# A change to a kernel

A Trainium2 kernel in Tile. Each change is traced through the code before it is run; then its result is given, and at the end why.

## The reference

~~~python
import math
import jax, jax.numpy as jnp
from jax import lax
import numpy as np
D_MODEL = 1024
BATCH = 1
SEQ = 512
DEPTH = 1
D_MIX = D_MODEL
D_A = D_MIX // 2
D_B = D_MIX // 2
BLK = 128
A_HEADS = 4
A_HD = D_A // A_HEADS
HEAD_DIM = 64
N_HEADS = D_B // HEAD_DIM
N_KV = 2
GQA = N_HEADS // N_KV
WINDOW = 128
NUM_BUCKETS = 32
MAX_DIST = 128
D_IN = 2 * D_A + D_B + 2 * N_KV * HEAD_DIM
N_GROUPS = 4
E_PER_GROUP = 8
N_EXPERTS = N_GROUPS * E_PER_GROUP
TOP_K = 2
D_FF_E = 256
PLE_DIM = 256
EPS = 1e-6
kernel_name = "hymba_gmlp_swa_hmoe_layer"
def rmsnorm(x, g):
    x32 = x.astype(jnp.float32)
    y = x32 * lax.rsqrt(jnp.mean(x32 * x32, axis=-1, keepdims=True) + EPS)
    return (y * g.astype(jnp.float32)).astype(x.dtype)
def layernorm(x, g, b):
    x32 = x.astype(jnp.float32)
    mu = jnp.mean(x32, axis=-1, keepdims=True)
    var = jnp.mean(jnp.square(x32 - mu), axis=-1, keepdims=True)
    y = (x32 - mu) * lax.rsqrt(var + EPS)
    return (y * g.astype(jnp.float32) + b.astype(jnp.float32)).astype(x.dtype)
def t5_bucket(rel):
    n = NUM_BUCKETS // 2
    max_exact = n // 2
    ret = jnp.where(rel > 0, n, 0)
    a = jnp.abs(rel)
    large = max_exact + (jnp.log(jnp.maximum(a, 1).astype(jnp.float32) / max_exact)
                         / math.log(MAX_DIST / max_exact) * (n - max_exact)).astype(jnp.int32)
    large = jnp.minimum(large, n - 1)
    return ret + jnp.where(a < max_exact, a, large)
def gmlp_group(u, v, ln_g, ln_b, w_s, b_s):
    B, S, _ = v.shape
    nc = S // BLK
    v = layernorm(v, ln_g, ln_b).reshape(B, nc, BLK, A_HEADS, A_HD)
    sv = jnp.einsum("hij,bcjhd->bcihd", w_s, v) + b_s.T[:, :, None]
    return u * sv.reshape(B, S, D_A)
def band(t):
    B, S = t.shape[:2]
    nb = S // BLK
    tp = jnp.pad(t, ((0, 0), (BLK, BLK), (0, 0), (0, 0)))
    tb = tp.reshape(B, nb + 2, BLK, N_KV, HEAD_DIM)
    return jnp.concatenate([tb[:, :-2], tb[:, 1:-1], tb[:, 2:]], axis=2)
def windowed_gqa(q, k, v, sink, bias_table):
    B, S, _ = q.shape
    nb = S // BLK
    q = q.reshape(B, nb, BLK, N_KV, GQA, HEAD_DIM)
    kb = band(k.reshape(B, S, N_KV, HEAD_DIM))
    vb = band(v.reshape(B, S, N_KV, HEAD_DIM))
    s = jnp.einsum("bnqkgd,bnjkd->bnkgqj", q, kb).astype(jnp.float32) * (HEAD_DIM ** -0.5)
    i = jnp.arange(BLK, dtype=jnp.int32)[:, None]
    j = jnp.arange(3 * BLK, dtype=jnp.int32)[None, :]
    rel = j - BLK - i
    bias = bias_table.astype(jnp.float32)[t5_bucket(rel)]
    bias = jnp.transpose(bias, (2, 0, 1)).reshape(N_KV, GQA, BLK, 3 * BLK)
    kpos = jnp.arange(nb, dtype=jnp.int32)[:, None, None] * BLK - BLK + j[None]
    valid = (jnp.abs(rel)[None] <= WINDOW) & (kpos >= 0) & (kpos < S)
    s = jnp.where(valid[None, :, None, None], s + bias, -1e30)
    sk = sink.astype(jnp.float32).reshape(N_KV, GQA, 1, 1)
    m = jnp.maximum(jnp.max(s, axis=-1, keepdims=True), sk)
    e = jnp.exp(s - m)
    denom = jnp.sum(e, axis=-1, keepdims=True) + jnp.exp(sk - m)
    pr = (e / denom).astype(vb.dtype)
    o = jnp.einsum("bnkgqj,bnjkd->bnqkgd", pr, vb)
    return o.reshape(B, S, N_HEADS * HEAD_DIM)
def hier_moe(xt, w_rg, b_rg, w_re, b_re, w_gate, w_up, w_down):
    T = xt.shape[0]
    rows = jnp.arange(T)
    pg = jax.nn.softmax((xt @ w_rg + b_rg).astype(jnp.float32), axis=-1)
    g_idx = jnp.argmax(pg, axis=-1)
    pg_top = pg[rows, g_idx]
    le = (xt @ w_re + b_re).astype(jnp.float32).reshape(T, N_GROUPS, E_PER_GROUP)
    pe = jax.nn.softmax(le[rows, g_idx], axis=-1)
    top_v, top_i = lax.top_k(pe, TOP_K)
    w = pg_top[:, None] * top_v / jnp.sum(top_v, axis=-1, keepdims=True)
    eidx = g_idx[:, None] * E_PER_GROUP + top_i
    comb = jnp.zeros((T, N_EXPERTS), jnp.float32).at[rows[:, None], eidx].add(w).astype(xt.dtype)
    y = jnp.zeros_like(xt)
    for e in range(N_EXPERTS):
        hdn = jax.nn.silu(xt @ w_gate[e]) * (xt @ w_up[e])
        y = y + comb[:, e:e + 1] * (hdn @ w_down[e])
    return y
def setup_inputs(seed: int = 0) -> dict:
    key = jax.random.key(seed)
    ks = jax.random.split(key, 32)
    def nrm(k, shape, scale):
        return jax.random.normal(k, shape, jnp.float32) * scale
    def gain(k, shape):
        return 1.0 + nrm(k, shape, 0.02)
    L = DEPTH
    return {
        "x": nrm(ks[0], (BATCH, SEQ, D_MODEL), 1.0),
        "p": nrm(ks[1], (DEPTH, BATCH, SEQ, PLE_DIM), 1.0),
        "rel_bias": nrm(ks[2], (NUM_BUCKETS, N_HEADS), 0.5),
        "g_mix": gain(ks[3], (L, D_MODEL)),
        "w_in": nrm(ks[4], (L, D_MODEL, D_IN), D_MODEL ** -0.5),
        "ln_v_g": gain(ks[5], (L, D_A)),
        "ln_v_b": nrm(ks[6], (L, D_A), 0.02),
        "w_spatial": nrm(ks[7], (L, A_HEADS, BLK, BLK), BLK ** -0.5),
        "b_spatial": 1.0 + nrm(ks[8], (L, A_HEADS, BLK), 0.1),
        "sink": nrm(ks[9], (L, N_HEADS), 0.5),
        "g_out_grp": gain(ks[10], (L, D_MIX)),
        "w_out": nrm(ks[11], (L, D_MIX, D_MODEL), D_MIX ** -0.5),
        "g_ffn": gain(ks[12], (L, D_MODEL)),
        "w_router_group": nrm(ks[13], (L, D_MODEL, N_GROUPS), D_MODEL ** -0.5),
        "b_router_group": nrm(ks[14], (L, N_GROUPS), 0.01),
        "w_router_expert": nrm(ks[15], (L, D_MODEL, N_EXPERTS), D_MODEL ** -0.5),
        "b_router_expert": nrm(ks[16], (L, N_EXPERTS), 0.01),
        "w_gate_e": nrm(ks[17], (L, N_EXPERTS, D_MODEL, D_FF_E), D_MODEL ** -0.5),
        "w_up_e": nrm(ks[18], (L, N_EXPERTS, D_MODEL, D_FF_E), D_MODEL ** -0.5),
        "w_down_e": nrm(ks[19], (L, N_EXPERTS, D_FF_E, D_MODEL), D_FF_E ** -0.5),
        "w_ple_proj": nrm(ks[20], (L, PLE_DIM, D_MODEL), PLE_DIM ** -0.5),
        "g_ple": gain(ks[21], (L, D_MODEL)),
        "w_ple_gate": nrm(ks[22], (L, D_MODEL, D_MODEL), D_MODEL ** -0.5),
        "b_ple_gate": nrm(ks[23], (L, D_MODEL), 0.02),
        "g_final": gain(ks[24], (D_MODEL,)),
    }
def reference(x, p, rel_bias, g_mix, w_in, ln_v_g, ln_v_b, w_spatial, b_spatial, sink,
              g_out_grp, w_out, g_ffn, w_router_group, b_router_group, w_router_expert,
              b_router_expert, w_gate_e, w_up_e, w_down_e, w_ple_proj, g_ple, w_ple_gate,
              b_ple_gate, g_final):
    B, S, D = x.shape
    h = x
    c0, c1, c2 = D_A, 2 * D_A, 2 * D_A + D_B
    c3 = c2 + N_KV * HEAD_DIM
    for i in range(DEPTH):
        a = rmsnorm(h, g_mix[i])
        z = a @ w_in[i]
        uv = jax.nn.gelu(z[..., :c1])
        y_a = gmlp_group(uv[..., :c0], uv[..., c0:c1], ln_v_g[i], ln_v_b[i],
                         w_spatial[i], b_spatial[i])
        y_b = windowed_gqa(z[..., c1:c2], z[..., c2:c3], z[..., c3:], sink[i], rel_bias)
        y = jnp.concatenate([rmsnorm(y_a, g_out_grp[i, :D_A]),
                             rmsnorm(y_b, g_out_grp[i, D_A:])], axis=-1)
        h = h + y @ w_out[i]
        m = rmsnorm(h, g_ffn[i]).reshape(B * S, D)
        h = h + hier_moe(m, w_router_group[i], b_router_group[i], w_router_expert[i],
                         b_router_expert[i], w_gate_e[i], w_up_e[i], w_down_e[i]).reshape(B, S, D)
        gate = jax.nn.sigmoid((h @ w_ple_gate[i] + b_ple_gate[i]).astype(jnp.float32)).astype(h.dtype)
        h = h + gate * rmsnorm(p[i] @ w_ple_proj[i], g_ple[i])
    return rmsnorm(h, g_final)
_drawn_inputs = setup_inputs
def setup_inputs(seed=0):
    import zlib
    import numpy as np
    out = dict(_drawn_inputs(seed))
    spreads = {}
    factors = {'ln_v_g': 19.358,
     'ln_v_b': 16.063,
     'sink': 8.0,
     'g_out_grp': 9.385,
     'b_router_group': 33.845,
     'b_router_expert': 23.592,
     'g_ple': 146.283,
     'b_ple_gate': 64.0,
     'g_final': 23.073,
     'b_spatial': 3.998,
     'g_ffn': 7.487}
    for name, (base, spread) in spreads.items():
        noise = np.random.default_rng([zlib.crc32(name.encode()), seed]).standard_normal(out[name].shape)
        drawn = base * np.exp(spread * noise) if base else spread * noise
        out[name] = __import__('jax').numpy.asarray(drawn.astype(out[name].dtype))
    for name, factor in factors.items():
        out[name] = (out[name] * factor).astype(out[name].dtype)
    return out
~~~

## The kernel

This version passes the check below. Parts that the changes do not touch are left out, as marked.

~~~python
import math
from contextlib import ExitStack
import numpy as np
import concourse.bass as bass
import concourse.tile as tile
from concourse import mybir
from concourse._compat import with_exitstack
F32 = mybir.dt.float32
F32R = mybir.dt.float32r
BF = mybir.dt.bfloat16
I32 = mybir.dt.int32
AF = mybir.ActivationFunctionType
OP = mybir.AluOpType
AX = mybir.AxisListType
EPS = 1e-6
TEST = 0
NORM = 2
PTV = ()
WLO = ()
LAG = dict(TT=0, SS=0.03, VV=0.127, VT=0.5, ST=0.5, TS=0.4, TV=0.4, SG=0.18, GV=0.1)
LOG = []
OPS = []
RANK = 1, 2, 3, 0
RB = 2, 1, 4
DONE = (3, 6, 8, 10, 11, 13)
FETCH = (4, 6, 8, 10, 11, 12, 13, 15)
WORK = (7, 9, 10, 12, 13, 15)
SEL = ((1, 7), (2, 9), (3, 11), (4, 12), (5, 13), (5, 14), (6, 14), (7, 14), (6, 15), (7, 15), (6, 16), (7, 16))
P_AT = (5, 6, 7, 8, 9, 10, 11, 12)
SIZE = dict(a=2048, e=1024, b=2048, c=2048, d=1024, s0=6144, s1=6144,
            **{f"s{i}{h}": n for i in range(2, 7) for h, n in (("a", 4096), ("b", 2048))})
def flat(v):
    return v.rearrange("p a b -> p (a b)")
def f32(v):
    return v.bitcast(F32)
AP = bass.AP
class Plan:
    def __init__(self, nc):
        self.on, self.rank, self.ops, self.mem, self.gate, self.psum = False, 0, [], {}, set(), {}
        for name, engine in zip("VSGTY", (nc.vector, nc.scalar, nc.gpsimd, nc.tensor, nc.sync)):
            setattr(self, name, Recorder(self, name, engine))
    def cost(self, e, method, out, args, kw):
        n = out.free_size()
        if method == "dma_start":
            return 0.06, 1.1
        if e == "T":
            if method == "transpose":
                return 0.108, 0.2
            if args[-1].dtype != F32:
                return max(n / 2400, 0.03), 0.2
            return max(n / (1200 if out.shape[0] == 64 else 600), 0.14), 0.2
        columns = sum(isinstance(a, AP) and a.free_size() == 1 for a in (*args[2:], *kw.values()))
        if e == "S":
            return 0.08 + n / 1200 + 0.05 * columns + (0.09 if "accum_out" in kw else 0), 0.13
        if e == "G":
            return 0.15 + n / (1100 if method == "tensor_scalar" else 460 if method == "tensor_tensor" else 280), 0.15
        columns = 0 if method.startswith("tensor_tensor") or method == "bn_aggr" else sum(
            isinstance(a, AP) and a.free_size() == 1 for a in args[2:4 if method == "tensor_scalar" else 3])
        fast = method in ("tensor_scalar", "tensor_copy") and args[1].space != bass.MemoryType.PSUM
        n = max(n, args[1].free_size() if len(args) > 1 else 0)
        if method == "tensor_tensor_reduce":
            return 0.13 + n / 960, 0.13
        return 0.066 + n / (1920 if fast else 960) + 0.062 * columns, 0.13
    def note(self, e, method, call, args, kw):
        outs = [kw["out"] if "out" in kw else args[0]] + ([kw["accum_out"]] if "accum_out" in kw else [])
        ins = [a for a in (*args[("out" not in kw):], *[v for k, v in kw.items() if k not in ("out", "accum_out")])
               if isinstance(a, AP)]
        i, after = len(self.ops), set(self.gate)
        for a, writes in [(a, False) for a in ins] + [(a, True) for a in outs]:
            where = self.where(a)
            if where is None:
                continue
            place, box = where
            kept = []
            for j, b, w in self.mem.get(place, ()):
                hit = box[0] < b[1] and b[0] < box[1] and box[2] < b[3] and b[2] < box[3]
                if (hit and (w or writes) or b[4] != box[4]) and j != i:
                    after.add(j)
                covered = writes and box[0] <= b[0] and b[1] <= box[1] and box[2] <= b[2] and b[3] <= box[3]
                if not covered or j == i:
                    kept.append((j, b, w))
            self.mem[place] = kept + [(i, box, writes)]
            if e == "T" and writes:
                after.add(self.psum.get(place, i))
                self.psum[place] = i
        after.discard(i)
        first = outs[0]
        busy, late = self.cost(e, method, first, args, kw)
        size = 0
        if method == "dma_start":
            size = 4 * first.free_size() * first.shape[0] / 360e3
        self.ops.append((e, busy, late, size, after, self.rank, call, args, kw))
    @staticmethod
    def where(a):
        if a.space == bass.MemoryType.DRAM:
            return None
        dims = a.ap
        row, parts = dims[0]
        size = 2 if a.dtype == BF else 4
        c0 = a.offset % row * size
        c1 = c0 + (sum(d * (n - 1) for d, n in dims[1:]) + 1) * size
        p0 = a.offset // row
        name = a.tensor.source_name
        return name.split("_")[0] if name.split("_")[0] in SIZE else name, (p0, p0 + parts, c0, c1, name)
    def issue(self):
        self.log = LOG; OPS.extend(self.ops); ops, self.ops, self.mem, self.psum, self.on = self.ops, [], {}, {}, False
        left = [len(o[4]) for o in ops]
        then = [[] for _ in ops]
        for i, o in enumerate(ops):
            for j in o[4]:
                then[j].append(i)
        ready = {i: 0.0 for i, n in enumerate(left) if not n}
        when = [0.0] * len(ops)
        free = dict.fromkeys("VSGTYD", 0.0)
        while ready:
            best = min(ready, key=lambda i: (max(ready[i], free[ops[i][0]]), ops[i][5], i))
            e, busy, late, size, _, _, call, args, kw = ops[best]
            start = max(ready.pop(best), free[e])
            free[e] = start + busy
            done = start + busy
            if size:
                free["D"] = max(done + late, free["D"]) + size
                done, late = free["D"], 1.0
            for i in then[best]:
                lag = late if size else LAG.get(e + ops[i][0], 0.15)
                when[i] = max(when[i], done + lag)
                left[i] -= 1
                if not left[i]:
                    ready[i] = when[i]
            self.log.append((e, start, busy, best)); call(*args, **kw)
class Recorder:
    def __init__(self, plan, name, engine):
        self.plan, self.name, self.engine = plan, name, engine
    def __getattr__(self, method):
        call = getattr(self.engine, method)
        def note(*args, **kw):
            if self.plan.on:
                return self.plan.note(self.name, method, call, args, kw)
            return call(*args, **kw)
        return note
@with_exitstack
def layer(ctx, tc, I, out, dbg=None):
    nc = tc.nc
    plan = Plan(nc)
    V, S, G, T, Y = plan.V, plan.S, plan.G, plan.T, plan.Y
    pool = ctx.enter_context(tc.tile_pool(name="sb", bufs=1))
    pp = ctx.enter_context(tc.tile_pool(name="ps", bufs=1, space=bass.MemoryType.PSUM))
    dr = ctx.enter_context(tc.tile_pool(name="dr", bufs=1, space=bass.MemoryType.DRAM))
    bank = [pp.tile([128, 512], F32, name=f"bank{i}") for i in range(8)]
    h_dr = dr.tile([512, 1024], F32, name="h_dr")
    y_dr = dr.tile([2176, 1024], F32, name="y_dr")
    class Region:
        n = 0
        def __init__(self, place, dt=F32):
            Region.n += 1
            self.words = SIZE[place]
            self.t = pool.tile([128, self.words], dt, tag=place, name=f"{place}_{Region.n}")
            self.top = 0
        def __call__(self, n, *dims, dt=None):
            o = self.top
            self.top += n
            assert self.top <= self.words, (self.top, self.words)
            v = self.t[:, o:o + n]
            if dt is not None:
                v = v.bitcast(dt)
            if len(dims) == 2:
                v = v.rearrange("p (a b) -> p a b", a=dims[0], b=dims[1])
            return v
    cst = pool.tile([128, 800], F32, name="cst")
# ... lines 170 to 188 left out
    wr = pool.tile([128, 8, 36], F32, name="wr")
    tris = pool.tile([128, 128], BF, name="tris")
    oness = pool.tile([128, 128], BF, name="oness")
    small = pool.tile([128, 216], F32, name="small")
    gtmp = pool.tile([128, 512], F32, name="gtmp")
# ... lines 194 to 204 left out
    def st(n=1):
        o = stq[0]
        stq[0] += n
        assert stq[0] <= 216
        return small[:, o:o + n]
    def rsqrt(y, s, n, c, w, src=None):
        V.tensor_scalar(s, s if src is None else src, c, EPS, op0=OP.mult, op1=OP.add)
        V.tensor_scalar(y.bitcast(I32), s.bitcast(I32), -0.5, 1597463007.0, op0=OP.mult, op1=OP.add)
        V.tensor_scalar(s, s, -0.5, None, op0=OP.mult)
        for _ in range(3):
            if n == 1:
                V.tensor_scalar(w, y, y, s, op0=OP.mult, op1=OP.mult)
                V.tensor_scalar(y, w, 1.5, y, op0=OP.add, op1=OP.mult)
            else:
                V.tensor_tensor(w, y, y, op=OP.mult)
                V.tensor_tensor(w, w, s, op=OP.mult)
                V.scalar_tensor_tensor(y, w, 1.5, y, op0=OP.add, op1=OP.mult)
    def split(hi, lo, raw, g):
        S.activation(hi, raw, AF.Copy, scale=g)
        V.scalar_tensor_tensor(lo, raw, g, f32(hi), op0=OP.mult, op1=OP.subtract)
    def mm3(ps, lh, ll, rh, rl, first, last):
        T.matmul(ps, lh, rh, start=first, stop=False)
        T.matmul(ps, lh, rl, start=False, stop=False)
        T.matmul(ps, ll, rh, start=False, stop=last)
# ... lines 229 to 234 left out
    def load_raw(src, n):
        r = raw[nraw[0] % 4][:, 0:n]
        nraw[0] += 1
        Y.dma_start(r, src)
        return r
# ... lines 240 to 256 left out
        S.activation(r, r, AF.Square, accum_out=ss[:, t:t + 1])
# ... lines 258 to 284 left out
    plan.on = True
# ... lines 286 to 306 left out
    PT = [f5(512) for _ in range(3)]
# ... lines 308 to 315 left out
    def around(qb):
        return [b for b in (qb - 1, qb, qb + 1) if 0 <= b < 4]
# ... lines 318 to 366 left out
    def att_stats(qb):
        for g in range(4):
            T.matmul(bank[4][:, 500:501], sq[:, g * 128:(g + 1) * 128], onesf[:, 0:1], start=g == 0, stop=g == 3)
        V.tensor_copy(ssb[:, qb:qb + 1], bank[4][:, 500:501])
    bst = st(6)
    gl_ = st(16)
    def gelu(o, ps, t):
        r, c = rst[:, t:t + 1], math.sqrt(2.0 / math.pi)
        S.activation(gtmp, ps, AF.Square, scale=r)
        G.tensor_scalar(gtmp, gtmp, 0.044715 * c, c, op0=OP.mult, op1=OP.add)
        V.scalar_tensor_tensor(gtmp, ps, r, gtmp, op0=OP.mult, op1=OP.mult)
        S.activation(gtmp, gtmp, AF.Tanh)
        V.scalar_tensor_tensor(o, gtmp, 1.0, ps, op0=OP.add, op1=OP.mult)
# ... lines 380 to 384 left out
        plan.rank = RANK[3]
        gelu(v, b, t)
        plan.rank = RANK[1]
# ... lines 388 to 393 left out
    def gate_u(t, b):
        r, b = slice(t * 128, (t + 1) * 128), bank[b]
        for k in range(8):
            plan.rank = RANK[2]
            mm3(b, xhi[:, k, r], xlo[:, k, r], wuh_[k // 4][:, k % 4], wul[:, k], k == 0, k == 7)
        plan.rank = RANK[3]
        gelu(ub[t % 2], b, t)
    def spatial(t):
        plan.rank = RANK[1]
# ... lines 403 to 409 left out
        S.activation(v, u, AF.Square, accum_out=gl[:, 4:5])
# ... lines 411 to 413 left out
    def gated(t):
        u = ub[t % 2]
        for h in range(4):
            c = slice(h * 128, (h + 1) * 128)
            T.transpose(bank[2][:, c], u[:, c], ident)
        S.activation(yah[:, t], bank[2], AF.Copy)
        V.tensor_tensor(yal[:, t], bank[2], f32(yah[:, t]), op=OP.subtract)
    def tok(y, t, k):
        return y[:, t, k * 128:(k + 1) * 128]
    PW = {}
    wide = lambda v: flat(v).rearrange("p (a b) -> p a b", a=4, b=1024)
    def halves_of(k):
        return [(k, slice(n * 512, n * 512 + 512)) for n in range(2)]
# ... lines 427 to 439 left out
    def load_b():
        for k in range(4):
            r = PW["wraw"][:, k]
            Y.dma_start(r, I["wo"][:, 4 + k])
            for k, c in halves_of(k):
                S.activation(PW["wbh"][:, k, c], r[:, c], AF.Copy, scale=gout[:, 4 + k:5 + k])
                (G if k in WLO else V).scalar_tensor_tensor(PW["wbl"][:, k, c], r[:, c], gout[:, 4 + k:5 + k],
                                                            f32(PW["wbh"][:, k, c]), op0=OP.mult, op1=OP.subtract)
    def project_a(t):
        for n in range(2):
            c = slice(n * 512, n * 512 + 512)
            for k in range(4):
                mm3(bank[n], tok(yah, t, k), tok(yal, t, k), PW["wah"][:, k, c], PW["wal"][:, k, c], k == 0, k == 3)
            V.tensor_tensor(PW["h1"][t][:, c], bank[n], PW["h1"][t][:, c], op=OP.add)
    A = [(q, v) for q in range(4) for v in range(2)]
    def attend(i):
        plan.rank = RANK[0]
        scores(*A[i])
        values(*A[i])
        if i % 2:
            att_stats(i // 2)
    def side(f, *a):
        plan.rank = RANK[1]
        f(*a)
# ... lines 464 to 496 left out
    after = {e: next((x for x in order[i + 1:] if place[x] == place[e]), None) for i, e in enumerate(order)}
    WE, seated = {}, {}
    def seat(p):
        if p not in seated:
            seated[p] = [Region(q) for q in ([p] if p in SIZE else [p + "a", p + "b"])]
        for r in seated[p]:
            r.top = 0
        return seated[p][0], seated[p][-1]
    def load_expert(e, part, cuts=1, cut=0, pooled=False):
        if part == 0 and cut == 0:
            r, r_ = seat(place[e])
            WE[e] = r(4096, 8, 512), r_(2048, 2, 1024)
        w, src = flat(WE[e][part]), I[("wgu", "wdn")[part]]
        if e == "extra":
            G.indirect_dma_start(out=w, out_offset=None, in_=src.rearrange("e p f -> (e p) f"),
                                 in_offset=bass.IndirectOffsetOnAxis(ap=widx[:, 0:1], axis=0))
            return
        n = w.shape[1] // cuts
        q = G if pooled else Y
        q.dma_start(w[:, cut * n:cut * n + n], src[e, :, cut * n:cut * n + n])
# ... lines 517 to 522 left out
    R = Region("d")
# ... lines 524 to 526 left out
    OH = R(4 * 48, dt=BF).rearrange("p (a b) -> p a b", a=4, b=96)
    E1 = R(64, dt=BF).rearrange("p (a b) -> p a b", a=4, b=32)
    E2 = R(64, dt=BF).rearrange("p (a b) -> p a b", a=4, b=32)
    KO = OH[:, :, 32:64]
# ... lines 531 to 534 left out
    RN = R(64, 2, 32)
    TT = R(96)
    RX, VR = R(12, 3, 4), R(12, 3, 4)
# ... lines 538 to 542 left out
    def hot(t, i):
        o = 128 * (2 * (t % 2) + i)
        return (gtmp, hots)[t // 2][:, o:o + 128]
# ... lines 546 to 601 left out
    def means(t):
        r, w, d = rsm[:, t], t2[:, t], dif[:, t]
        V.reciprocal(r, rn[:, t])
        V.tensor_tensor(w, r, r, op=OP.mult)
        V.tensor_tensor(w, w, ms0[:, t], op=OP.mult)
        V.tensor_scalar(w, w, -0.5, 1.5, op0=OP.mult, op1=OP.add)
        V.tensor_tensor(r, r, w, op=OP.mult)
        V.tensor_tensor(d[:, :, 0:4], lg_[:, t, 0:4], wide(gm_[:, t], 4), op=OP.subtract)
        V.tensor_tensor(d[:, :, 4:5], top[:, t, 1:2], top[:, t, 0:1], op=OP.subtract)
        V.tensor_tensor(d, d, wide(r, 5), op=OP.mult)
        for i, E in enumerate((E1, E2)):
            V.tensor_tensor(RW[:, t, i, 32:64], E[:, t], wide(r, 32), op=OP.mult)
# ... lines 614 to 622 left out
        plan.gate = known
# ... lines 624 to 627 left out
    for t in range(4):
        project(t)
        if t == 3:
            written = {len(plan.ops) - 1}
        route(t)
    sides = (slice(0, 64), 0), (slice(64, 128), 1)
    for p, o in sides:
        V.tensor_scalar(idx[p], bank[7][p, o:32:2], 4096.0, None, op0=OP.add)
    known, plan.rank = {len(plan.ops) - 1}, RB[2]
    for t, gate in ((slice(0, 3), rooted), (slice(3, 4), known)):
        plan.gate = gate if t.start else set()
        means(t)
        plan.gate = gate
        weights(t)
    plan.gate = set()
    for p, o in sides:
        V.tensor_copy(rcol[p], bank[6][p, 32 + o:64:2])
        V.tensor_copy(wcol[p], bank[6][p, o:32:2])
    plan.gate = set()
    for e in order[:5]:
        load_expert(e, 0)
        load_expert(e, 1)
    plan.gate = written
    load_expert(order[5], 0)
    with tc.manual_schedule():
        plan.issue()
    def tables():
        oh = gtmp.rearrange("p (a b) -> p a b", a=4, b=128)
        e4 = gtmp[:, 0:128].rearrange("p (a b) -> p a b", a=4, b=32)
        V.tensor_tensor(t3, tops[:, :, 0], tops[:, :, 1], op=OP.max)
        ends = t3[:, :, None].to_broadcast([128, 4, 32])
        V.tensor_tensor(KO, iota32[:, None, :].to_broadcast([128, 4, 32]), ends, op=OP.is_equal)
# ... lines 660 to 663 left out
        for t in range(4):
            for s in range(t):
                T.matmul(c[:, 32 * t:32 * t + 32], oness, KO[:, s], start=s == 0, stop=False, skip_group_check=True)
            T.matmul(c[:, 32 * t:32 * t + 32], tris, KO[:, t], start=t == 0, stop=True, skip_group_check=True)
        V.tensor_tensor(e4, KO, c.rearrange("p (a b) -> p a b", a=4, b=32), op=OP.mult)
        V.tensor_reduce(ps_, e4, axis=AX.X, op=OP.add)
        V.tensor_copy(TT, bank[7][:, 0:96])
        over = sc
        V.tensor_scalar(over, TT[:, 0:32], 64.5, None, op0=OP.is_gt)
        V.scalar_tensor_tensor(lm, over, 1.0, iota32, op0=OP.mult, op1=OP.mult, accum_out=t1[:, 0:1])
        V.tensor_scalar(t1[:, 0:1], t1[:, 0:1], 31.0, 128.0, op0=OP.min, op1=OP.mult)
        V.tensor_scalar(widx, t1[:, 0:1], tokp1[:, 0:1], -1.0, op0=OP.add, op1=OP.add)
        yield
        for i, (E, k, w) in enumerate(((E1, k1, w1), (E2, k2, w2))):
            V.tensor_scalar(t3, k, -64.0, None, op0=OP.add)
            V.tensor_tensor(e4, E, over[:, None, :].to_broadcast([128, 4, 32]), op=OP.mult)
            V.tensor_reduce(t1, e4, axis=AX.X, op=OP.add)
            V.tensor_tensor(RX[:, 0], tokneg, t1, op=OP.mult)
            V.tensor_tensor(RX[:, 1], w, t1, op=OP.mult)
            V.tensor_tensor(RX[:, 2], rsm, t1, op=OP.mult)
            V.tensor_tensor(oh, iota128[:, None, :].to_broadcast([128, 4, 128]),
                            t3[:, :, None].to_broadcast([128, 4, 128]), op=OP.is_equal)
            yield
            for t in range(4):
                T.matmul(bank[7][:3, 256:384], RX[:, :, t], oh[:, t], start=i == 0 and t == 0, stop=i == 1 and t == 3,
                         skip_group_check=True)
            yield
        V.tensor_copy(tblT[:3], bank[7][:3, 256:384])
        yield
        T.transpose(bank[7][:, 384:387], tblT[:3], ident[:3, :3])
        V.tensor_copy(t1[:, 0:3], bank[7][:, 384:387])
        V.tensor_scalar(jidx, t1[:, 0:1], 4096.0, None, op0=OP.add)
        V.tensor_copy(jw, t1[:, 1:2])
        V.tensor_copy(jr, t1[:, 2:3])
        yield
        V.tensor_copy(VR[:, 0], tokp1)
        for i, k in enumerate((k1, k2)):
            r = VR[:, 1 + i]
            V.tensor_scalar(r, tops[:, :, i], 64.0, 128.0, op0=OP.mult, op1=OP.add)
            V.tensor_scalar(t1, r, -1.0, -64.0, op0=OP.mult, op1=OP.add)
            V.scalar_tensor_tensor(t1, k, 63.5, t1, op0=OP.is_gt, op1=OP.mult)
            V.tensor_tensor(r, r, k, op=OP.add)
            V.tensor_tensor(r, r, t1, op=OP.add)
            V.tensor_scalar(r, r, 2175.0, None, op0=OP.min)
        yield
        V.tensor_tensor(e4, KO, TT[:, None, 64:96].to_broadcast([128, 4, 32]), op=OP.mult)
        V.tensor_reduce(t2, e4, axis=AX.X, op=OP.add)
        V.tensor_tensor(ps_, ps_, t2, op=OP.add)
        V.tensor_tensor(th, first9[:, None, :].to_broadcast([128, 4, 9]),
                        ps_[:, :, None].to_broadcast([128, 4, 9]), op=OP.is_le)
        V.tensor_reduce(t2, th, axis=AX.X, op=OP.add)
        V.tensor_tensor(c8, th[:, :, 0:8], th[:, :, 1:9], op=OP.subtract)
        V.scalar_tensor_tensor(t2, t2, -64.0, ps_, op0=OP.mult, op1=OP.add)
        V.tensor_scalar(t2, t2, 64.0, None, op0=OP.add)
        yield
        V.tensor_tensor(oh, iotaD[:, None, :].to_broadcast([128, 4, 128]),
                        t2[:, :, None].to_broadcast([128, 4, 128]), op=OP.is_equal)
        for t in range(4):
            V.tensor_tensor(R24[t], c8[:, t, None, :].to_broadcast([128, 3, 8]),
                            VR[:, :, t:t + 1].to_broadcast([128, 3, 8]), op=OP.mult)
        yield
        for t in range(4):
            T.matmul(bank[7][:24, 0:128], flat(R24[t]), oh[:, t], start=t == 0, stop=t == 3)
        yield
        V.tensor_copy(tblT[:24], bank[7][:24, 0:128])
        yield
        T.transpose(bank[7][:, 128:152], tblT[:24], ident[:24, :24])
        V.tensor_copy(place_, bank[7][:, 128:152])
        V.tensor_scalar(t3[:, 0:1], half, -2.0, None, op0=OP.add)
        V.tensor_scalar(fidx[:, 0:8], place_[:, 0:8], 2.0, t3[:, 0:1], op0=OP.mult, op1=OP.add)
        V.tensor_scalar(fidx[:, 8:24], place_[:, 8:24], 2.0, half, op0=OP.mult, op1=OP.add)
        yield
        V.tensor_reduce(t1[:, 0:1], over, axis=AX.X, op=OP.add)
        V.tensor_scalar(t1[:, 0:1], t1[:, 0:1], 1.5, None, op0=OP.is_gt)
        V.tensor_reduce(t1[:, 1:2], TT[:, 0:32], axis=AX.X, op=OP.max)
        V.scalar_tensor_tensor(bad, t1[:, 1:2], 192.5, t1[:, 0:1], op0=OP.is_gt, op1=OP.add)
        if TEST == 1:
            V.tensor_scalar(bad, bad, 1.0, None, op0=OP.add)
        yield
        V.memset(t1[:, 0:1], 0.0 if TEST < 2 else 1.0)
        for b in range(6):
            e = 64 + 2 * DONE[b] + 2
            V.scalar_tensor_tensor(t1[:, 0:1], TT[:, e:e + 1], 64.0 * (b + 1) - 0.5, t1[:, 0:1],
                                   op0=OP.is_lt, op1=OP.add)
        V.tensor_copy(late, t1[:, 0:1])
        for b, j in SEL:
            yield
            p = slice(0, 64)
            for i in range(2):
                V.tensor_scalar(t3[p, i:i + 1], place_[p, 8 + 8 * i + b:9 + 8 * i + b], -float(first_row(j)), None, op0=OP.add)
            V.tensor_scalar(sT[p], iota128[p], t3[p, 0:1], None, op0=OP.is_equal)
            V.scalar_tensor_tensor(sT[p], iota128[p], t3[p, 1:2], sT[p], op0=OP.is_equal, op1=OP.add)
            yield
            T.transpose(bank[7][:, 0:64], sT[p], ident[p, p])
            V.tensor_copy(sel[b, j], bank[7][:, 0:64])
    fa, fc, fb, fe = Region("a"), Region("c"), Region("b"), Region("e")
    xg = [fa(1024), fa(1024)]
    sg, hT = fe(256), fe(256, 2, 128)
    xT, sT, tblT = fc(1024, 8, 128), fc(128), fc(128)
    sel = {bj: gtmp[:, 64 * i:64 * i + 64] if i < 8 else fc(64) for i, bj in enumerate(SEL)}
    yo = [fb(1024), fb(1024)]
    def load_after(j, part):
        x = [after[e] for e in jobs[j] if after[e] is not None]
        cuts = 2 if x == [30, 31] else 1
        for c in range(cuts):
            for e in x:
                load_expert(e, part, cuts, c)
    def gather_rows(dst, src, ix, bound):
        return G.indirect_dma_start(out=dst, out_offset=None, in_=src,
                                    in_offset=bass.IndirectOffsetOnAxis(ap=ix, axis=0),
                                    bounds_check=bound, oob_is_err=False)
    def slots(j):
        e = jobs[j][0]
        return (jidx, jw, jr) if e == "extra" else [v[:, e // 2:e // 2 + 1] for v in (idx, wcol, rcol)]
    def tokens_in(j):
        gather_rows(xg[j % 2], h_dr[:, :], slots(j)[0], 511)
    def tokens_T(j):
        for i in range(8):
            T.transpose(bank[i // 4][:, (i % 4) * 128:(i % 4 + 1) * 128], xg[j % 2][:, i * 128:(i + 1) * 128], ident)
    def tokens_T2():
        for i in range(2):
            V.tensor_tensor(xT[:, 4 * i:4 * i + 4], bank[i].rearrange("p (a b) -> p a b", a=4, b=128),
                            gffnT[:, 4 * i:4 * i + 4, None].to_broadcast([128, 4, 128]), op=OP.mult)
    def rows_of(j):
        return [slice(0, 128)] if len(jobs[j]) == 1 else [slice(0, 64), slice(64, 128)]
    def gate_up(j):
        for k in range(8):
            for e, r in zip(jobs[j], rows_of(j)):
                T.matmul(bank[2][r, :], xT[:, k, r], WE[e][0][:, k, :], start=k == 0, stop=k == 7)
    def hidden(j):
        r = slots(j)[2]
        S.activation(sg, bank[2][:, 0:256], AF.Silu, scale=r)
        V.scalar_tensor_tensor(sg, bank[2][:, 256:512], r, sg, op0=OP.mult, op1=OP.mult)
    def hidden_T():
        for i in range(2):
            T.transpose(bank[4][:, i * 128:(i + 1) * 128], sg[:, i * 128:(i + 1) * 128], ident)
        V.tensor_copy(flat(hT), bank[4][:, 0:256])
    def down(j, n):
        for k in range(2):
            for e, r in zip(jobs[j], rows_of(j)):
                T.matmul(bank[5 + n][r, :], hT[:, k, r], WE[e][1][:, k, n * 512:n * 512 + 512], start=k == 0, stop=k == 1)
    def scaled(j):
        wc = slots(j)[1]
        S.activation(yo[j % 2][:, 0:512], bank[5], AF.Copy, scale=wc)
        V.tensor_scalar(yo[j % 2][:, 512:1024], bank[6], wc, None, op0=OP.mult)
    def first_row(j):
        e = jobs[j][0]
        return 0 if e == "extra" else 128 + 64 * e
    def rows_out(j):
        r0 = first_row(j)
        Y.dma_start(y_dr[r0:r0 + 128, :], yo[j % 2])
    L = {}
# ... lines 816 to 840 left out
    def p_in(b):
        gather_rows(L["pg"][b % 2], halves(I["p"]), fidx[:, b:b + 1], 1023)
    def f_in(b, n):
        q = b % 3
        ix = [fidx[:, i * 8 + b:i * 8 + b + 1] for i in range(3)]
        for v in (L["fy"][q], L["fz"][b % 2]):
            G.memset(v, 0.0)
        gather_rows(L["fx"][q], halves(h_dr[:, :]), ix[0], 1023)
        gather_rows(L["fy"][q], halves(y_dr[0:n, :]), ix[1], 2 * n - 1)
        gather_rows(L["fz"][b % 2], halves(y_dr[0:n, :]), ix[2], 2 * n - 1)
    def f_out(b):
        G.indirect_dma_start(out=halves(out), out_offset=bass.IndirectOffsetOnAxis(ap=fidx[:, b:b + 1], axis=0),
                             in_=L["fx" if TEST else "fy"][b % 3], in_offset=None)
    def p_T(b):
        T.transpose(bank[0][:, 0:128], L["pg"][b % 2], ident)
        V.tensor_copy(flat(L["pT"]), bank[0][:, 0:128])
    def p_proj(b):
        for k in range(2):
            for n in range(2):
                T.matmul(bank[7][64 * n:64 * n + 64, :], L["pT"][:, k], L["wp"][:, k, n * 512:n * 512 + 512],
                         start=k == 0, stop=k == 1)
        S.activation(L["fple"][b % 5], bank[7], AF.Square, accum_out=fst[:, 0:1])
    def total(v, g, first=True, last=True):
        T.matmul(bank[g][:, 500:501], L["pair"], v, start=first, stop=last)
    def rstd(o, g):
        rsqrt(o, fst[:, 1:2], 1, 1.0 / 1024, fst[:, 2:3], bank[g][:, 500:501])
    def p_norm(b):
        V.scalar_tensor_tensor(L["fple"][b % 5], bank[7], fst[:, 3:4], L["gple"], op0=OP.mult, op1=OP.mult)
    def f_sel(b, js, g=3, first=True, last=True):
        for n in range(2):
            for j in js:
                T.matmul(bank[g][64 * n:64 * n + 64, :], sel[b, j], yo[j % 2][:, n * 512:n * 512 + 512],
                         start=first and j == js[0], stop=last and j == js[-1])
    def last_jobs(b):
        return [j for c, j in SEL if c == b]
    def f_add(b):
        fx, fy, fz = L["fx"][b % 3], L["fy"][b % 3], L["fz"][b % 2]
        V.tensor_tensor(fx, fx, fy, op=OP.add)
        V.tensor_tensor(fx, fx, fz, op=OP.add)
    def f_add2(b, g=3):
        fx = L["fx"][b % 3]
        V.tensor_tensor(fx, fx, bank[g], op=OP.add)
    def f_T(b, g=0):
        for i in range(4):
            T.transpose(bank[g][:, 128 * i:128 * i + 128], L["fx"][b % 3][:, i * 128:(i + 1) * 128], ident)
    def f_T2(g=0, fT=None):
        fT = flat(L["fT"] if fT is None else fT)
        S.activation(fT[:, 0:256], bank[g][:, 0:256], AF.Copy)
        V.tensor_copy(fT[:, 256:512], bank[g][:, 256:512])
    def f_gate(b, g=3, ks=range(8), fT=None, cs=(0, 512)):
        fT = L["fT"] if fT is None else fT
        for k in ks:
            w = L["wg"][0][:, k] if k < 4 else L["wg"][k // 2 - 1][:, k % 2]
            for n in range(2):
                T.matmul(bank[g][64 * n:64 * n + 64, cs[0]:cs[1]], fT[:, 2 * (k % 4) + k // 4],
                         w[:, n * 512 + cs[0]:n * 512 + cs[1]], start=k == 0, stop=k == 7)
    def f_post(b, g=3, cs=(0, 512), o=4):
        c = slice(*cs)
        fx, fy, fple = L["fx"][b % 3][:, c], L["fy"][b % 3][:, c], L["fple"][b % 5][:, c]
        V.tensor_tensor(fy, bank[g][:, c], L["bpl"][:, c], op=OP.add)
        S.activation(fy, fy, AF.Sigmoid)
        V.tensor_tensor(fy, fy, fple, op=OP.mult)
        V.tensor_tensor(fx, fx, fy, op=OP.add)
        S.activation(fy, fx, AF.Square, accum_out=fst[:, o:o + 1])
    def f_norm(b):
        q = b % 3
        V.scalar_tensor_tensor(L["fy"][q], L["fx"][q], fst[:, 5:6], L["gfin"], op0=OP.mult, op1=OP.mult)
    fetch, work, pwork = FETCH, WORK, P_AT
    rows_n = [128 + 128 * min(FETCH[b] + (FETCH[b] < 4), 13) for b in range(8)]
    with tc.manual_schedule():
        for j in range(3):
            if j < 2:
                tokens_in(j)
        load_expert(order[5], 1, pooled=True)
        load_expert(order[6], 0, pooled=True)
        load_expert(order[6], 1, pooled=True)
        fill = tables()
        tokens_T(0)
        tokens_T2()
        tokens_in(2)
        norm = None
        for j in range(nj):
            b = work.index(j) if j in work else None
            p = pwork.index(j) if j in pwork else None
            if p is not None:
                p_T(p)
                if p + 2 < 8:
                    p_in(p + 2)
            gate_up(j)
            for _ in range(1 if j else 3):
                next(fill, None)
            load_after(j, 0)
            hidden(j)
            if norm is not None:
                total(fst[:, 4:5], 7)
            if j + 1 < nj:
                tokens_T(j + 1)
                tokens_T2()
            next(fill, None)
            if j + 3 < nj:
                tokens_in(j + 3)
            hidden_T()
            if norm is not None:
                rstd(fst[:, 5:6], 7)
                if j == nj - 1:
                    f_norm(norm)
                    f_out(norm)
                    norm = None
            if b is not None:
                f_add(b)
                if last_jobs(b):
# ... lines 952 to 954 left out
                    f_in(7, rows_n[7])
            if j == nj - 1:
                f_sel(6, [14, 15], 3, last=False)
                f_sel(7, [14, 15], 1, last=False)
                f_add(6)
                f_add(7)
            next(fill, None)
            if p is not None:
                p_proj(p)
            down(j, 0)
            if p is not None:
                total(fst[:, 0:1], 1)
            if b is not None:
                f_T(b)
                f_T2()
            down(j, 1)
            scaled(j)
            if j < nj - 2:
                rows_out(j)
            next(fill, None)
            load_after(j, 1)
            if norm is not None:
                f_norm(norm)
                f_out(norm)
                norm = None
            if p is not None:
                rstd(fst[:, 3:4], 1)
                p_norm(p)
            if b is not None:
                f_gate(b)
                f_post(b)
# ... lines 986 to 991 left out
            for c in range(8):
                if fetch[c] == j and c < 7:
                    f_in(c, rows_n[c])
        f_sel(6, [16], 3, first=False)
        f_add2(6, 3)
        f_sel(7, [16], 1, first=False)
# ... lines 998 to 1010 left out
        total(fst[:, 4:5], 6, last=False)
        total(fst[:, 6:7], 6, first=False)
        f_gate(7, 2, range(4, 8), fT7, c0)
        rstd(fst[:, 5:6], 6)
# ... lines 1015 to 1018 left out
        f_post(7, 5, c1, 6)
        total(fst[:, 4:5], 6, last=False)
        total(fst[:, 6:7], 6, first=False)
        rstd(fst[:, 5:6], 6)
        f_norm(7)
        f_out(7)
    def again():
        rows_out(nj - 2)
        rows_out(nj - 1)
        for b in range(8):
            p_in(b)
            f_in(b, 2176)
            f_add(b)
            finish(b)
            G.indirect_dma_start(out=halves(out), out_offset=bass.IndirectOffsetOnAxis(ap=fidx[:, b:b + 1], axis=0),
                                 in_=L["fx" if TEST == 1 else "fy"][b % 3], in_offset=None)
    def finish(b):
# ... lines 1036 to 1108 left out
def bucket(rel):
    n, exact = 16, 8
    a = np.abs(rel)
    large = exact - 1 + sum((a >= lo).astype(np.int64) for lo in (8, 12, 16, 23, 32, 46, 64, 91))
    return np.where(rel > 0, n, 0) + np.where(a < exact, a, large)
def lay_out(inputs):
# ... lines 1115 to 1144 left out
    rows = np.stack([np.asarray(inputs["b_ple_gate"])[0], np.asarray(inputs["g_ple"])[0], np.asarray(inputs["g_final"])])
# ... lines 1146 to 1149 left out
    cols = [
        np.eye(128, dtype=f),
        full(np.tile(np.arange(64, dtype=f), 2)),
# ... lines 1153 to 1173 left out
def build(arrays, dbg=None):
    import concourse.bacc as bacc
    nc = bacc.Bacc("TRN2", target_bir_lowering=False, num_devices=1)
    I = {n: nc.dram_tensor(f"in_{n}", a.shape, mybir.dt.from_np(a.dtype), kind="ExternalInput").ap() for n, a in arrays.items()}
    out = nc.dram_tensor("out_0", (512, 1024), F32, kind="ExternalOutput").ap()
    d = {n: nc.dram_tensor(f"dbg_{n}", s, F32, kind="ExternalOutput").ap() for n, s in (dbg or {}).items()}
    with tile.TileContext(nc) as tc:
        layer(tc, I, out, d)
    return nc
def kernel(**inputs):
    from concourse.bass_utils import run_bass_kernel_spmd as run
    arrays = lay_out(inputs)
    nc = build(arrays)
    r = run(nc, [{f"in_{n}": a for n, a in arrays.items()}], core_ids=[0])
    return r.results[0]["out_0"].reshape(1, 512, 1024)
~~~

## The check

Each version is built for the chip and then run in the instruction-level simulator with its race detector on. The run must end, and the outputs must be finite and agree with the reference within bounds. A version can fail by a data race, a semaphore race, a deadlock, NaN or inf, wrong values, a read of memory that it has not written, or a refusal by the build. The simulator fills memory that was never written with NaN and refuses most reads of bytes that still belong to an earlier tile. Tile gives a tile its slot at its first write; tiles of one tag take their slots in the order in which the code first writes them, while other ready work may be reordered; a deadlock over slots is found when the kernel is built. The race detector takes semaphore waits and drains, with what follows from them, as order. Queue order serves between TensorE's matmuls and transposes, except in the row-tile case below; on another engine it does not order a compute instruction's write after an earlier compute instruction's read, whatever the distance. It also counts as data races, when nothing orders them, two engines on one PSUM bank and 32-partition quadrant, reads included; two matmuls from different row tiles of one tiling mode into one bank and quadrant; and two Pool instructions in which different Q7 cores both read or both write the same 16 partitions, the cores being counted from each operand's start partition. A wait on an engine's compute instruction covers its earlier compute instructions. Most reads of SBUF or PSUM bytes last written under another tensor's name are refused, padding included.

## Change 1, to the kernel above

~~~diff
--- before.py
+++ after.py
@@ -41,8 +41,10 @@
             setattr(self, name, Recorder(self, name, engine))
     def cost(self, e, method, out, args, kw):
         n = out.free_size()
-        if method == "dma_start":
-            return 0.06, 1.1
+        if "dma_start" in method:
+            return 1.04 if e == "G" else 0.06, 1.1
+        if method == "memset":
+            return 0.1 + n / 960, 0.15
         if e == "T":
             if method == "transpose":
                 return 0.108, 0.2
@@ -63,8 +65,9 @@
         return 0.066 + n / (1920 if fast else 960) + 0.062 * columns, 0.13
     def note(self, e, method, call, args, kw):
         outs = [kw["out"] if "out" in kw else args[0]] + ([kw["accum_out"]] if "accum_out" in kw else [])
-        ins = [a for a in (*args[("out" not in kw):], *[v for k, v in kw.items() if k not in ("out", "accum_out")])
-               if isinstance(a, AP)]
+        ins = [getattr(a, "ap", a) if type(a) is bass.IndirectOffsetOnAxis else a
+               for a in (*args[("out" not in kw):], *[v for k, v in kw.items() if k not in ("out", "accum_out")])]
+        ins = [a for a in ins if isinstance(a, AP)]
         i, after = len(self.ops), set(self.gate)
         for a, writes in [(a, False) for a in ins] + [(a, True) for a in outs]:
             where = self.where(a)
@@ -87,13 +90,18 @@
         first = outs[0]
         busy, late = self.cost(e, method, first, args, kw)
         size = 0
-        if method == "dma_start":
+        if "dma_start" in method:
+            first = next(a for a in (first, *ins) if a.space != bass.MemoryType.DRAM)
             size = 4 * first.free_size() * first.shape[0] / 360e3
         self.ops.append((e, busy, late, size, after, self.rank, call, args, kw))
     @staticmethod
     def where(a):
         if a.space == bass.MemoryType.DRAM:
-            return None
+            name, (row, rows), n = a.tensor.name, a.ap[0], a.ap[-1][1]
+            if "dr" not in name.split("_"):
+                return None
+            c = a.offset % 1024 if row == 1024 else 0
+            return name, (a.offset // 1024, (a.offset + row * rows - 1) // 1024 + 1 - (c > 0), c, c + (n if row == 1024 else 1024), name)
         dims = a.ap
         row, parts = dims[0]
         size = 2 if a.dtype == BF else 4
@@ -649,8 +657,6 @@
         load_expert(e, 1)
     plan.gate = written
     load_expert(order[5], 0)
-    with tc.manual_schedule():
-        plan.issue()
     def tables():
         oh = gtmp.rearrange("p (a b) -> p a b", a=4, b=128)
         e4 = gtmp[:, 0:128].rearrange("p (a b) -> p a b", a=4, b=32)
@@ -673,7 +679,6 @@
         V.scalar_tensor_tensor(lm, over, 1.0, iota32, op0=OP.mult, op1=OP.mult, accum_out=t1[:, 0:1])
         V.tensor_scalar(t1[:, 0:1], t1[:, 0:1], 31.0, 128.0, op0=OP.min, op1=OP.mult)
         V.tensor_scalar(widx, t1[:, 0:1], tokp1[:, 0:1], -1.0, op0=OP.add, op1=OP.add)
-        yield
         for i, (E, k, w) in enumerate(((E1, k1, w1), (E2, k2, w2))):
             V.tensor_scalar(t3, k, -64.0, None, op0=OP.add)
             V.tensor_tensor(e4, E, over[:, None, :].to_broadcast([128, 4, 32]), op=OP.mult)
@@ -683,19 +688,15 @@
             V.tensor_tensor(RX[:, 2], rsm, t1, op=OP.mult)
             V.tensor_tensor(oh, iota128[:, None, :].to_broadcast([128, 4, 128]),
                             t3[:, :, None].to_broadcast([128, 4, 128]), op=OP.is_equal)
-            yield
             for t in range(4):
                 T.matmul(bank[7][:3, 256:384], RX[:, :, t], oh[:, t], start=i == 0 and t == 0, stop=i == 1 and t == 3,
                          skip_group_check=True)
-            yield
         V.tensor_copy(tblT[:3], bank[7][:3, 256:384])
-        yield
         T.transpose(bank[7][:, 384:387], tblT[:3], ident[:3, :3])
         V.tensor_copy(t1[:, 0:3], bank[7][:, 384:387])
         V.tensor_scalar(jidx, t1[:, 0:1], 4096.0, None, op0=OP.add)
         V.tensor_copy(jw, t1[:, 1:2])
         V.tensor_copy(jr, t1[:, 2:3])
-        yield
         V.tensor_copy(VR[:, 0], tokp1)
         for i, k in enumerate((k1, k2)):
             r = VR[:, 1 + i]
@@ -705,7 +706,6 @@
             V.tensor_tensor(r, r, k, op=OP.add)
             V.tensor_tensor(r, r, t1, op=OP.add)
             V.tensor_scalar(r, r, 2175.0, None, op0=OP.min)
-        yield
         V.tensor_tensor(e4, KO, TT[:, None, 64:96].to_broadcast([128, 4, 32]), op=OP.mult)
         V.tensor_reduce(t2, e4, axis=AX.X, op=OP.add)
         V.tensor_tensor(ps_, ps_, t2, op=OP.add)
@@ -715,31 +715,25 @@
         V.tensor_tensor(c8, th[:, :, 0:8], th[:, :, 1:9], op=OP.subtract)
         V.scalar_tensor_tensor(t2, t2, -64.0, ps_, op0=OP.mult, op1=OP.add)
         V.tensor_scalar(t2, t2, 64.0, None, op0=OP.add)
-        yield
         V.tensor_tensor(oh, iotaD[:, None, :].to_broadcast([128, 4, 128]),
                         t2[:, :, None].to_broadcast([128, 4, 128]), op=OP.is_equal)
         for t in range(4):
             V.tensor_tensor(R24[t], c8[:, t, None, :].to_broadcast([128, 3, 8]),
                             VR[:, :, t:t + 1].to_broadcast([128, 3, 8]), op=OP.mult)
-        yield
         for t in range(4):
             T.matmul(bank[7][:24, 0:128], flat(R24[t]), oh[:, t], start=t == 0, stop=t == 3)
-        yield
         V.tensor_copy(tblT[:24], bank[7][:24, 0:128])
-        yield
         T.transpose(bank[7][:, 128:152], tblT[:24], ident[:24, :24])
         V.tensor_copy(place_, bank[7][:, 128:152])
         V.tensor_scalar(t3[:, 0:1], half, -2.0, None, op0=OP.add)
         V.tensor_scalar(fidx[:, 0:8], place_[:, 0:8], 2.0, t3[:, 0:1], op0=OP.mult, op1=OP.add)
         V.tensor_scalar(fidx[:, 8:24], place_[:, 8:24], 2.0, half, op0=OP.mult, op1=OP.add)
-        yield
         V.tensor_reduce(t1[:, 0:1], over, axis=AX.X, op=OP.add)
         V.tensor_scalar(t1[:, 0:1], t1[:, 0:1], 1.5, None, op0=OP.is_gt)
         V.tensor_reduce(t1[:, 1:2], TT[:, 0:32], axis=AX.X, op=OP.max)
         V.scalar_tensor_tensor(bad, t1[:, 1:2], 192.5, t1[:, 0:1], op0=OP.is_gt, op1=OP.add)
         if TEST == 1:
             V.tensor_scalar(bad, bad, 1.0, None, op0=OP.add)
-        yield
         V.memset(t1[:, 0:1], 0.0 if TEST < 2 else 1.0)
         for b in range(6):
             e = 64 + 2 * DONE[b] + 2
@@ -747,13 +741,11 @@
                                    op0=OP.is_lt, op1=OP.add)
         V.tensor_copy(late, t1[:, 0:1])
         for b, j in SEL:
-            yield
             p = slice(0, 64)
             for i in range(2):
                 V.tensor_scalar(t3[p, i:i + 1], place_[p, 8 + 8 * i + b:9 + 8 * i + b], -float(first_row(j)), None, op0=OP.add)
             V.tensor_scalar(sT[p], iota128[p], t3[p, 0:1], None, op0=OP.is_equal)
             V.scalar_tensor_tensor(sT[p], iota128[p], t3[p, 1:2], sT[p], op0=OP.is_equal, op1=OP.add)
-            yield
             T.transpose(bank[7][:, 0:64], sT[p], ident[p, p])
             V.tensor_copy(sel[b, j], bank[7][:, 0:64])
     fa, fc, fb, fe = Region("a"), Region("c"), Region("b"), Region("e")
@@ -907,19 +899,21 @@
         V.scalar_tensor_tensor(L["fy"][q], L["fx"][q], fst[:, 5:6], L["gfin"], op0=OP.mult, op1=OP.mult)
     fetch, work, pwork = FETCH, WORK, P_AT
     rows_n = [128 + 128 * min(FETCH[b] + (FETCH[b] < 4), 13) for b in range(8)]
-    with tc.manual_schedule():
-        for j in range(3):
-            if j < 2:
-                tokens_in(j)
+    if True:
+        plan.rank = 10
+        tokens_in(0)
+        tokens_in(1)
         load_expert(order[5], 1, pooled=True)
         load_expert(order[6], 0, pooled=True)
         load_expert(order[6], 1, pooled=True)
-        fill = tables()
         tokens_T(0)
         tokens_T2()
         tokens_in(2)
+        tables()
         norm = None
         for j in range(nj):
+            R = 10 + 4 * j
+            plan.rank = R
             b = work.index(j) if j in work else None
             p = pwork.index(j) if j in pwork else None
             if p is not None:
@@ -927,8 +921,6 @@
                 if p + 2 < 8:
                     p_in(p + 2)
             gate_up(j)
-            for _ in range(1 if j else 3):
-                next(fill, None)
             load_after(j, 0)
             hidden(j)
             if norm is not None:
@@ -936,7 +928,6 @@
             if j + 1 < nj:
                 tokens_T(j + 1)
                 tokens_T2()
-            next(fill, None)
             if j + 3 < nj:
                 tokens_in(j + 3)
             hidden_T()
@@ -958,7 +949,6 @@
                 f_sel(7, [14, 15], 1, last=False)
                 f_add(6)
                 f_add(7)
-            next(fill, None)
             if p is not None:
                 p_proj(p)
             down(j, 0)
@@ -971,7 +961,6 @@
             scaled(j)
             if j < nj - 2:
                 rows_out(j)
-            next(fill, None)
             load_after(j, 1)
             if norm is not None:
                 f_norm(norm)
@@ -1022,6 +1011,8 @@
         rstd(fst[:, 5:6], 6)
         f_norm(7)
         f_out(7)
+    with tc.manual_schedule():
+        plan.issue()
     def again():
         rows_out(nj - 2)
         rows_out(nj - 1)
~~~

### Trace

1. The diff, in order.
   - `cost`: `"dma_start" in method` now takes indirect DMAs, and memset gets a price. This affects only the times that `issue` reckons with, and so the order in which it calls ready ops.
   - `note`: `ins` unwraps `bass.IndirectOffsetOnAxis` to its `ap` (idx, fidx, jidx, widx).
   - `note`: `size` uses the first operand that is not in DRAM.
   - `where`: DRAM tensors whose name has a `dr` part (h_dr, y_dr) get a row and column box.
   - The first `plan.issue()` goes, so the first phase and the job loop become one list.
   - `tables`: every printed `yield` goes. It touches bank 7, gtmp, `small` (widx, jidx, fidx and others), region c (tblT, sT, some sel) and region d.
   - Job loop: `if True:`, `tables()` called once before the loop, `R = 10 + 4 * j; plan.rank = R`, and the `next(fill, None)` lines removed.
   - One `plan.issue()` under `manual_schedule` after `f_out(7)`.

2. What can go wrong in general? `issue` calls instructions in an order that honours `o[4]`, and Tile places the waits for that order. A dependence missing from `note` therefore shows up as wrong values or a stale read. A cycle is impossible, because `after` holds only smaller indices. The operands are taken one kind at a time below.

3. Offset operands. `gather_rows` passes `out=dst, out_offset=None, in_=src, in_offset=IndirectOffsetOnAxis(ap=ix, ...), bounds_check=..., oob_is_err=False`.
   - `outs = [kw["out"]]`. `ins` keeps `in_` and the unwrapped `ix`; None, the integer and the boolean fall to `isinstance(a, AP)`.
   - For tokens_in(0), `ix` is a column of `idx`, written by `V.tensor_scalar(idx[p], bank[7]...)`, so the read hits that box.
   - For tokens_in(4) at j = 1, `jidx` (if job 4 is the extra) is recorded in `tables()`, before the loop.
   - widx is written there too, before any `load_after`. Closed by the unwrapping line.

4. DRAM boxes, by numbers.
   - `y_dr[r0:r0+128, :]` with r0 = 128: row 1024, rows 128, offset 131072, c = 0. The box is rows 128 to 256, columns 0 to 1024.
   - A half-width row write at r0 = 128, column 512: (131584 + 131072 − 1)//1024 + 1 − 1 = 256, columns 512 to 1024. Correct.
   - If `halves` merges rows into 512-word halves, `y_dr[0:640]` has row 512 and 1280 rows. The end is (655360 − 1)//1024 + 1 = 640, with all columns. Correct.

5. Do fetches still follow the stores they need? `rows_n` for FETCH (4, 6, 8, 10, 11, 12, 13, 15) is 640, 896, 1152, 1408, 1536, 1664, 1792, 1792.
   - f_in(0) is recorded at j = 4 after `rows_out(4)`. Its source box, 0 to 640, meets every earlier store below row 640, so it depends on them.
   - f_in(4), n = 1536, is recorded at j = 11 after that job's store, and f_in(7) near the end reads to 1792.
   - Later stores inside a box wait for the gather, because `hit and (w or writes)` covers a write after a read.
   - tokens_in reads all of h_dr. Its writers in `project` are partly left out, but any store through a recorder now hits that box. The gate also stays at `written`, which adds a dependence to every op of the loop.

6. Can `plan.gate = written`, never reset, name a wrong op? `written` holds an index of `plan.ops`. Since the first issue is gone, the list is the same one, so the index is still right and smaller than every later index.

7. `tables()` as a plain call. If a `yield` survived, it would build a generator and do nothing. The printed ones go one by one: after widx, two in the E loop, after the tblT[:3] copy, after jr, after VR, after t2, after R24, after the matmuls, after the tblT[:24] copy, after fidx, after bad, and two in SEL. Lines 660 to 663 are left out; nothing printed puts a yield there. Names such as `fc`, `sel` and `first_row` are bound before the call.

8. Does the earlier place of `tables` overwrite anything?
   - gtmp: `oh` (512 words) is used twice, then `sel` for i < 8 fills gtmp[:, 0:512]. Each sel copy overlaps the reads of `oh`, so it waits for them.
   - sT is rewritten for each of the 12 SEL entries, and each rewrite depends on the previous transpose, which read it.
   - Region c: 1024 + 128 + 128 + 4·64 = 1536 of 2048 words.
   - f_sel comes later in the record than every sel write.

9. Bank 7. Tables uses columns 0:152 and 256:387 among others, `total` uses 500:501, and `p_proj` from j = 5 uses all columns.
   - Could another start flag fall between the two halves of the RX accumulation (start at i = 0, t = 0; stop at i = 1, t = 3)? The Trainium skill (PSUM page) says a first matmul clears the bits over the bank and written quadrants.
   - `after.add(self.psum.get(place, i))` chains every TensorE write to one bank in recorded order, and nothing else is recorded between those eight matmuls.
   - The same chain keeps `total(..., 6, last=False)` beside its second half, and holds bank 3 (job 6) and bank 1 (job 7) in program order.
   - Other engines on other columns of a bank: Tile's tracking in issued order supplies the waits. The printed K < 128 operands (tblT[:3], tblT[:24], sT[0:64]) all start at partition 0, so no second row tile arises there.

10. Slots. Regions a, c, b and e get new tiles while first-phase ops may still be waiting. For a new name, `b[4] != box[4]` makes every access depend on each kept access of the old tile. A dropped entry was covered by a write that itself depends on it. So the first write of fa, fc, fb or fe is issued after the old tile's last use, and no slot cycle forms. Expert seats reuse one tile per place: `load_after(0, 0)` overwrites what `gate_up(0)` read, recorded earlier, and the boxes hit. The L regions (816 to 840) are left out; the same rule covers them.

11. Pool operations. In f_in, the memset of fy and the gather into it share a box, so zero comes first; f_add reads after both; the next user of q = b % 3 waits for the `f_out` read, since `in_` is an input. f_out writes `out_0`, which has no `dr` part and is untracked, but nothing recorded in print reads it. For `size` there, `next` finds the fidx column, which is SBUF.

12. `R` loses the Region object to an integer. Every printed use, `R(64, 2, 32)` and the like, runs before the loop, and `tables` is called before it too. `cost` receives a memset with one argument and returns before `args[1]`; `T` uses positional operands. After `issue`, `self.on` is False, so `again` and `finish` emit directly, as they did.

13. Weighing. No printed line loses a dependence. The riskiest new access is the f_in gather from y_dr, which the list scheduler could have moved ahead of the rows_out stores; the new `return name, (a.offset // 1024, ...)` in `where` closes it. The remaining risk lies in left-out lines that issue work outside the recorder. The forecast is a pass.

Verdict before the run: it passes the check (chance of passing: 76 in 100).

### Result

The version passed the check.

## Why change 1 passed

A near version produced NaN or inf:

~~~text
NonfiniteError: y_dr_72 has 6144 nan elements, 9.375% of the runs that the gather moves
~~~

From that version to this one:

~~~diff
--- before.py
+++ after.py
@@ -98,8 +98,9 @@
     def where(a):
         if a.space == bass.MemoryType.DRAM:
-            name = a.tensor.name
-            print("DR", name, a.ap, a.offset)
-            return None
-            return name, (0, 1, a.offset, a.offset + sum(d * (n - 1) for d, n in a.ap) + 1, name)
+            name, (row, rows), n = a.tensor.name, a.ap[0], a.ap[-1][1]
+            if "dr" not in name.split("_"):
+                return None
+            c = a.offset % 1024 if row == 1024 else 0
+            return name, (a.offset // 1024, (a.offset + row * rows - 1) // 1024 + 1 - (c > 0), c, c + (n if row == 1024 else 1024), name)
         dims = a.ap
         row, parts = dims[0]
~~~

The riskiest point is the gather in `f_in`, `gather_rows(L["fy"][q], halves(y_dr[0:n, :]), ix[1], 2 * n - 1)`. It reads what `rows_out` wrote with `Y.dma_start(y_dr[r0:r0 + 128, :], yo[j % 2])`. In the original, the job loop was emitted in program order, so the stores came first. Change 1 hands both to `plan.issue()`, which calls a ready op by time and rank. Only `o[4]` holds it back.

The deciding rule comes from the code: `note` skips an operand whose `where` gives None, so such an access makes no dependence. The near version returned None for every DRAM operand, so nothing tied the gather to the stores.

Its message fits: `y_dr_72 has 6144 nan elements`, 9.375% of 65536, which is 12 runs of 512 words out of 128. The gather was issued before some of its rows had been stored, and never-written memory is NaN. Which call it was, `fy` or `fz` and which block, is not named; an `f_in` gather is likely.

In this version `"dr" not in name.split("_")` is false for `y_dr_72`, and the returned box overlaps every store below row n. `hit and (w or writes)` then makes the gather depend on those stores.

On a chip. No chip run of this version is shown, and a pass in the simulator leaves that open.

The trace in hindsight. The forecast was right. Step 5, with the boxes of step 4, decided it; step 13 named the gather that the near run broke.

False details:
- Step 2, "shows up as wrong values or a stale read": the near run gave NaN from rows never written.
- Step 8, "`oh` (512 words) is used twice": it is filled and read three times, twice in the E loop and once from `iotaD` for the R24 matmuls; the `sel` copies come after all three.
- Step 9, "nothing else is recorded between those eight matmuls": seven Vector ops of the second trip are, though none writes bank 7.
- Step 9, "bank 3 (job 6) and bank 1 (job 7)": 6 and 7 are output blocks; the jobs are 14, 15 and 16.
- Step 12, "a memset with one argument": it has two, such as `(v, 0.0)`.

Steps 7 and 10 leaned on left-out lines (660 to 663, 816 to 840). The pass settles those doubts for the check.

To carry over. When hand-ordered DMAs are handed to a list scheduler that builds its own dependences, check that DRAM scratch tensors and indirect offsets are recorded as operands, and compare each gather's row box with the stores it must follow.
